# A change to a kernel

A Trainium2 kernel in raw Bass. Each change is traced through the code before it is run; then its result is given, and at the end why.

## The inputs

From the reference program:

~~~python
D_MODEL = 1024
BATCH = 1
SEQ = 2048
DEPTH = 1
CHUNK = 64
N_META = 16
Q_BLOCK = 128
MIX_WIDTH = D_MODEL
EPS = 1e-6
NEG = -1e30
DA_HEADS = 4
DA_WIDTH = MIX_WIDTH // 2
DA_V_DIM = DA_WIDTH // DA_HEADS
DA_HEAD_DIM = DA_V_DIM // 2
DA_QK = DA_HEADS * 2 * DA_HEAD_DIM
MLA_HEADS = 4
MLA_WIDTH = MIX_WIDTH - DA_WIDTH
MLA_V = MLA_WIDTH // MLA_HEADS
MLA_NOPE = 128
MLA_ROPE = 64
MLA_Q_RANK = D_MODEL // 4
MLA_KV_RANK = D_MODEL // 8
ROPE_THETA = 10000.0
IN_SIZES = (DA_QK, DA_QK, DA_WIDTH, MLA_Q_RANK, MLA_KV_RANK, MLA_ROPE)
IN_WIDTH = sum(IN_SIZES)
IN_SPLITS = tuple(int(s) for s in np.cumsum(IN_SIZES)[:-1])
D_FF = 4 * D_MODEL
kernel_name = "hymba_diffattn_mla_sandwich_block"
_drawn_inputs = setup_inputs
def setup_inputs(seed: int = 0) -> dict:
    key = jax.random.key(seed)
    ks = jax.random.split(key, 24)
    f32 = jnp.float32
    def nrm(k, shape, scale):
        return jax.random.normal(k, shape, f32) * scale
    def gain(k, shape):
        return 1.0 + 0.02 * jax.random.normal(k, shape, f32)
    return {
        "x": nrm(ks[0], (BATCH, SEQ, D_MODEL), 1.0),
        "meta_tokens": nrm(ks[1], (N_META, D_MODEL), 1.0),
        "g_attn_pre": gain(ks[2], (DEPTH, D_MODEL)),
        "w_in": nrm(ks[3], (DEPTH, D_MODEL, IN_WIDTH), D_MODEL ** -0.5),
        "da_lambda_q1": nrm(ks[4], (DEPTH, DA_HEAD_DIM), 0.1),
        "da_lambda_k1": nrm(ks[5], (DEPTH, DA_HEAD_DIM), 0.1),
        "da_lambda_q2": nrm(ks[6], (DEPTH, DA_HEAD_DIM), 0.1),
        "da_lambda_k2": nrm(ks[7], (DEPTH, DA_HEAD_DIM), 0.1),
        "g_da_sub": gain(ks[8], (DEPTH, DA_V_DIM)),
        "g_mla_q": gain(ks[9], (DEPTH, MLA_Q_RANK)),
        "w_mla_q_up": nrm(ks[10], (DEPTH, MLA_Q_RANK, MLA_HEADS * (MLA_NOPE + MLA_ROPE)), MLA_Q_RANK ** -0.5),
        "g_mla_kv": gain(ks[11], (DEPTH, MLA_KV_RANK)),
        "w_mla_kv_up": nrm(ks[12], (DEPTH, MLA_KV_RANK, MLA_HEADS * (MLA_NOPE + MLA_V)), MLA_KV_RANK ** -0.5),
        "w_o": nrm(ks[13], (DEPTH, MIX_WIDTH, D_MODEL), MIX_WIDTH ** -0.5),
        "g_attn_post": gain(ks[14], (DEPTH, D_MODEL)),
        "g_mlp_pre": gain(ks[15], (DEPTH, D_MODEL)),
        "w_ff1": nrm(ks[16], (DEPTH, D_MODEL, D_FF), D_MODEL ** -0.5),
        "w_ff2": nrm(ks[17], (DEPTH, D_FF, D_MODEL), D_FF ** -0.5),
        "g_mlp_post": gain(ks[18], (DEPTH, D_MODEL)),
    }
def setup_inputs(seed=0):
    import zlib
    import numpy as np
    out = dict(_drawn_inputs(seed))
    spreads = {}
    factors = {'g_da_sub': 26.389,
     'g_mla_q': 8.0,
     'g_mla_kv': 8.0,
     'g_attn_post': 10.396,
     'g_mlp_pre': 38.593,
     'g_mlp_post': 62.882,
     'da_lambda_k1': 4.626,
     'da_lambda_q2': 4.882}
    for name, (base, spread) in spreads.items():
        noise = np.random.default_rng([zlib.crc32(name.encode()), seed]).standard_normal(out[name].shape)
        drawn = base * np.exp(spread * noise) if base else spread * noise
        out[name] = __import__('jax').numpy.asarray(drawn.astype(out[name].dtype))
    for name, factor in factors.items():
        out[name] = (out[name] * factor).astype(out[name].dtype)
    return out
~~~

## The kernel

This version passes the check below. Parts that the changes do not touch are left out, as marked.

~~~python
import math
from contextlib import ExitStack
import numpy as np
import concourse.bass as bass
from concourse import mybir
F32 = mybir.dt.float32
F32R = mybir.dt.float32r
ALU = mybir.AluOpType
ACT = mybir.ActivationFunctionType
AX = mybir.AxisListType
P = 128
D = 1024
SEQ = 2048
META = 16
L = SEQ + META
CHUNK = 64
NT = SEQ // P
KD = D // P
# ... lines 19 to 21 left out
DA_H, DA_HD, DA_V = 4, 64, 128
# ... lines 23 to 50 left out
class Memory:
    def __init__(self, nc, ctx, used):
        self.nc, self.ctx, self.used, self.sems = nc, ctx, used, []
        ctx.callback(self.close)
# ... lines 55 to 58 left out
    def ps(self, name, cols=512):
        return self.ctx.enter_context(self.nc.psum_tensor(name, [P, cols], F32))
# ... lines 61 to 69 left out
class Projection:
    def __init__(self, mem):
        self.w_hi, self.w_lo = (mem.sb(f"w_{s}", [P, 2, KD * P], F32R) for s in ("hi", "lo"))
        self.o_hi, self.o_lo = (mem.sb(f"o_{s}", [P, L], F32R) for s in ("hi", "lo"))
        self.stored = [mem.sem(f"qk_stored{q}") for q in range(len(EVEN_CHUNKS))]
        self.w_hi_ready, self.w_lo_ready = mem.sem("cv_w_hi_ready"), mem.sem("cv_w_lo_ready")
# ... lines 76 to 78 left out
def in_proj(nc, io, scr, u_hi, u_lo, ident, g_col, eps, cv_w, up, shared):
    NM, NQ, FIRST, STEP = 2 * DA_W // P, len(EVEN_CHUNKS), 2, 2
# ... lines 81 to 83 left out
    w_hi, w_lo, o_hi, o_lo, stored = shared.w_hi, shared.w_lo, shared.o_hi, shared.o_lo, shared.stored
    with ExitStack() as ctx:
        mem = Memory(nc, ctx, io.used)
# ... lines 87 to 95 left out
        ps = [mem.ps(f"qk_ps{q}") for q in range(NQ - 1)] + [pt[0][:, 0:512]]
        const_loaded, eps_ready = mem.sem("ni_const_loaded"), mem.sem("ni_eps_ready")
# ... lines 98 to 102 left out
        w_gained, w_hi_ready, w_lo_ready = (mem.sem(f"qk_w_{s}") for s in ("gained", "hi_ready", "lo_ready"))
# ... lines 104 to 114 left out
        with nc.Block() as block:
# ... lines 116 to 292 left out
            def _(pe):
# ... lines 294 to 308 left out
                def product(m, u):
                    pe.wait_ge(w_lo_ready, m + 1)
                    for q, (c0, n) in enumerate(EVEN_CHUNKS):
                        if isinstance(m, int) and m == FIRST:
                            pe.wait_ge(lo_ready, NQ * FIRST - (1 if q == 0 else 0))
                        else:
                            pe.wait_ge(lo_ready, NQ * (m - 1) + q + 1)
                        sums(ps[q], u, c0, n)
# ... lines 317 to 339 left out
def cv_proj(nc, io, scr, u_hi, u_lo, ident, g_col, eps, cv_w, up, shared):
    W = CV_W
    NP = 4
    with ExitStack() as ctx:
        mem = Memory(nc, ctx, io.used)
        w_hi = [shared.w_hi, mem.sb("cv_w_hi", [P, 2, KD * P], F32R)]
        w_lo = [shared.w_lo, mem.sb("cv_w_lo", [P, 2, KD * P], F32R)]
# ... lines 347 to 355 left out
        ps = [mem.ps(f"cv_ps{i}") for i in range(2)]
        pt = [mem.ps(f"cv_pt{i}") for i in range(2)]
        w_loaded, w_gained = mem.sem("cv_w_loaded"), mem.sem("cv_w_gained")
        w_hi_ready, w_lo_ready = shared.w_hi_ready, shared.w_lo_ready
# ... lines 360 to 368 left out
        with nc.Block() as block:
# ... lines 370 to 507 left out
            def _(pe):
                def product(m):
                    c0, rows = TILES[m % N]
                    if m >= N + 2:
                        pe.wait_ge(v_copied, m - 1 - N)
                    elif m >= 2:
                        pe.wait_ge(cn_ready, m - 1)
                    for k in range(KD):
                        if m % N == 0 and k % KP == 0:
                            pe.wait_ge(w_lo_ready, NP * (m // N) + k // KP + 1)
                        for i, (a, w) in enumerate(((u_hi, w_hi), (u_hi, w_lo), (u_lo, w_hi))):
                            t = pe.matmul(ps[m % 2][0:rows, :], a[:, k, c0:c0 + rows], quarter_of(w, k // KP)[:, k % KP],
                                          start=(k == 0 and i == 0), stop=(k == KD - 1 and i == 2))
                        if m == N - 1 and k % KP == KP - 1 and k < KD - 1:
                            t.then_inc(w_read, 1)
                    t.then_inc(sums_ready, 1)
# ... lines 524 to 541 left out
WQ = NQF + 2 * NR
# ... lines 543 to 558 left out
        to = up.q_raw[:, k]
# ... lines 560 to 572 left out
def mla_up(nc, io, scr, ident, up, ahead):
    KQ = QR // P
    NPC = SEQ // 512
    with ExitStack() as ctx:
        mem = Memory(nc, ctx, io.used)
# ... lines 578 to 587 left out
        w_hi = mem.sb("mu_w_hi", [P, KQ, WQ], F32R)
        w_lo = mem.sb("mu_w_lo", [P, KQ, WQ], F32R)
        trig = mem.sb("mu_trig", [P, 2, SEQ])
        rot = mem.sb("mu_rot", [P, 2, 2, 512])
        NB = 8
        ps = [mem.ps(f"mu_ps{i}") for i in range(NB)]
# ... lines 594 to 612 left out
        bank, first_banks = 0, []
# ... lines 614 to 625 left out
        def cols(piece):
# ... lines 627 to 639 left out
        with nc.Block() as block:
# ... lines 641 to 678 left out
            def _(act):
                act.wait_ge(up.gained, KQ)
                act.activation(w_hi[:, :, NQF:WQ], q_raw[:, :, NQF:WQ], ACT.Copy).then_inc(rope_w_hi, 1)
                for i, (kind, *_) in enumerate(jobs):
                    if i in WO_AT:
                        part = WO_AT[i]
                        act.wait_ge(wo_loaded, 16 * part + 16)
                        if part:
                            act.preload_act_table_set("natural_log_exp_and_others")
                            act.wait_ge(sums_ready, jobs.index(("vo", 1, 1)) + 1)
# ... lines 689 to 697 left out
            def _(dve):
                dve.wait_ge(rope_w_hi, 1)
                dve.tensor_tensor(w_lo[:, :, NQF:WQ], q_raw[:, :, NQF:WQ], f32(w_hi[:, :, NQF:WQ]), ALU.subtract).then_inc(rope_w_lo, 1)
                for i, (kind, *args) in enumerate(jobs):
# ... lines 702 to 704 left out
                    if kind in ("turn", "fold"):
                        hi, lo = folded(i)
                        dve.wait_ge(fold_hi_ready, folds.index(i) + 1)
                        dve.tensor_tensor(lo, at(i)[:, :], f32(hi), ALU.subtract).then_inc(taken["dve"], 1)
                    elif kind == "rope":
# ... lines 710 to 714 left out
                        for part in range(2):
                            dve.tensor_tensor(rot[:, r % 2, part], ps[(first_banks[i] + part) % NB][:, :],
                                              trig[:, part, cols(args[0])], ALU.mult).then_inc(rot_ready, 1)
# ... lines 718 to 722 left out
            def _(pe):
# ... lines 724 to 728 left out
                def made(job):
                    pe.wait_ge(taken["dve"], taken_by[jobs.index(job)])
                for i, (kind, *args) in enumerate(jobs):
# ... lines 732 to 748 left out
                    elif kind == "vo":
                        h, half = args
# ... lines 751 to 795 left out
def load_q(sp, scr, ahead, h, g):
    for j, src in enumerate((scr.qk_hi, scr.qk_lo)):
        sp.dma_start(f32(ahead.q[64 * j:64 * j + 64, g % 2]),
                     by_component(src, h, slice(META + 512 * g, META + 512 * g + 512))).then_inc(ahead.q_loaded[g % 2], 16)
def load_first_head(sp, io, scr, ahead, g):
    c0, n = KEY_PIECES[g]
    cols, back_cols = slice(c0, c0 + n), slice(L - c0 - n, L - c0)
    if g < 2:
        load_q(sp, scr, ahead, 0, g)
    for j, src in enumerate((scr.qk_hi, scr.qk_lo)):
        for half in range(2):
            sp.dma_start(f32(ahead.keys[half * 64:half * 64 + 64, j::2, cols]),
                         by_component(src, DA_H, cols)).then_inc(ahead.start_loaded[g], 16)
    sp.dma_start(ahead.bias[:, back_cols], io.bias[0, :, back_cols]).then_inc(ahead.start_loaded[g], 16)
def load_latent_q(sp, scr, ahead, h, pair, u, g):
    cols, q_raw = slice(512 * g, 512 * g + 512), f32(ahead.q[:, g % 2])
    sp.dma_start(q_raw[:, 0], flat(scr.mq[ds(h, 1), :, cols])).then_inc(ahead.latent_q_loaded[g % 2], 16)
    for half in range(2):
        sp.dma_start(q_raw[64 * half:64 * half + 64, 1],
                     flat(scr.mqr[ds(pair, 1), u * 64:u * 64 + 64, cols])).then_inc(ahead.latent_q_loaded[g % 2], 16)
class LatentStart:
    def __init__(self, nc, mem, ctx, da_ctx):
        right = lambda ctx, name, shape, dt=F32: aligned(nc, ctx, name, shape, dt, side="right")
        self.o_out = right(ctx, "o_out", [P, 2, 512])
        with ExitStack() as place:
            self.second = right(place, "da_second", [P, 2, L])
        self.qs = right(ctx, "ml_qs", [P, 2, 3, 512], F32R)
        right(da_ctx, "da_second_rest", [P, 2 * L + -2 * L % P - 6 * 512])
        self.q_hi_ready, self.q_split = mem.sem("ml_q_hi_ready"), mem.sem("ml_q_split")
def attention(nc, io, scr, ident, ahead, latent):
    H = DA_H
# ... lines 827 to 829 left out
    with ExitStack() as ctx:
        mem = Memory(nc, ctx, io.used)
# ... lines 832 to 848 left out
        NSB = 4
        ps_s = [mem.ps(f"da_ps_s{i}") for i in range(NSB)]
# ... lines 851 to 940 left out
            return [("product" if t < tiles_of(g) else "out", b, g) + ((t,) if t < tiles_of(g) else ())
                    for b, g in groups for t in range(tiles_of(g) + 1)]
# ... lines 943 to 958 left out
        def first_tile(g, t):
            return max(0, t - 1 - 4 * g)
# ... lines 961 to 967 left out
        with nc.Block() as block:
            @block.sync
            def _(sp):
                def load_keys(h, u):
                    for j, src in enumerate((scr.qk_hi, scr.qk_lo)):
                        for half in range(2):
                            sp.dma_start(f32(keys[u][half * 64:half * 64 + 64, j::2, :]),
                                         by_component(src, h + DA_H, slice(0, L))).then_inc(keys_loaded[u], 16)
# ... lines 976 to 981 left out
                def load_v(h, g):
                    cols = ds(h * P, P)
                    sp.dma_start(v[:, 4 * g:4 * g + 4, :],
                                 scr.v[META + 512 * g:META + 512 * g + 512, cols].rearrange("(t p) n -> p t n", p=P)).then_inc(v_loaded[g], 16)
                    if g == 0:
                        sp.dma_start(v_meta[:, :], scr.v[0:META, cols]).then_inc(v_loaded[g], 16)
# ... lines 988 to 992 left out
                def head(h, pair, u):
                    first, last = isinstance(h, int) and h == 0, isinstance(h, int) and h == H - 1
# ... lines 995 to 1139 left out
            def _(pe):
# ... lines 1141 to 1156 left out
                def turn(h, g, t, u, **at):
# ... lines 1158 to 1162 left out
                    elif not (isinstance(h, int) and h == 0):
                        pe.wait_ge(copied, NKT * (h - 1) + last_user(n, NTB) + 1)
                    for b in range(first_tile(g, t), 4):
                        m = pe.transpose(ps_t[n % NTB][0:rows_of, P * b:P * b + P], row(4 * g + b, u)[:, k0:k0 + rows_of], ident[:, :])
                    m.then_inc(pT_ready, 1)
                def product(h, g, t, **at):
                    n, rows_of = kt_base[g] + t, key_cols(t)[1]
                    pe.wait_ge(copied, NKT * h + n + 1)
                    if t == 0:
                        pe.wait_ge(v_loaded[0], 32 * (h + 1))
                        if not (isinstance(h, int) and h == 0 and g == 0):
                            pe.wait_ge(o_copied, NG * h + g)
                    elif t % 4 == 1 and t > 1:
                        pe.wait_ge(v_loaded[t // 4], 16 * (h + 1))
                    c0 = P * first_tile(g, t)
                    pe.matmul(ps_o[:, c0:512], v_meta[:, :] if t == 0 else v[:, t - 1], pT[0:rows_of, n % NPT, c0:512],
# ... lines 1179 to 1185 stand in the diff
        self.qs, self.o_out = latent.qs, latent.o_out
        self.q_hi_ready, self.q_split = latent.q_hi_ready, latent.q_split
        self.y = self.v_raw[:, 0:2 * KD].rearrange("p (u k) t -> p u k t", u=2)
        first = self.qs[:, :, :, :].rearrange("p a b n -> p (a b n)")
        self.y_hi, self.y_lo, self.y_hi_second = (first[:, D * i:D * i + D].rearrange("p (k t) -> p k t", k=KD) for i in range(3))
        self.w_hi, self.w_lo = ([wide[:, k, D * i:D * i + D] for k in range(self.W_AHEAD)] for i in range(2))
        self.y_loaded = [mem.sem(f"mo_y_loaded{u}") for u in range(2)]
        self.w_loaded = [mem.sem(f"mo_w_loaded{v}") for v in range(4)]
        self.w_gained, self.w_hi_ready, self.w_lo_ready = (mem.sem(f"mo_{s}") for s in ("w_gained", "w_hi_ready", "w_lo_ready"))
        self.sq_ready, self.mean_ready, self.log_ready, self.rstd_ready, self.normed = (
# ... lines 1196 to 1201 stand in the diff
def load_mix_y(sp, scr, mix, t, u):
    sp.dma_start(mix.y[:, u], scr.yT[:, :, ds(t * P, P)].rearrange("f p t -> p f t")).then_inc(mix.y_loaded[u], 16)
def latent_attention(nc, io, scr, ident, work, ahead, mix):
    H = MLA_H
    NG = NT // 4
    scale = MLA_SCALE
    with ExitStack() as ctx:
        mem = Memory(nc, ctx, io.used)
# ... lines 1210 to 1228 left out
        NSB = 4
        ps_s = [mem.ps(f"ml_ps_s{i}") for i in range(NSB)]
# ... lines 1231 to 1309 left out
            return [("product" if t < tiles_of(g) else "out", b, g) + ((t,) if t < tiles_of(g) else ())
                    for b, g in groups for t in range(tiles_of(g) + 1)]
# ... lines 1312 to 1331 left out
        def first_tile(g, t):
            return max(0, t - 1 - 4 * g)
        def last_user(n, slots):
            return max(a for a in range(NKT) if a % slots == n)
        with nc.Block() as block:
            @block.sync
            def _(sp):
# ... lines 1339 to 1366 left out
                sp.dma_start(work[:, :, :], io.w_o[0, 0:DA_W, :].rearrange("(k p) n -> p k n", p=P)).then_inc(w_o_loaded, 16)
# ... lines 1368 to 1375 left out
                sp.wait_ge(o_stored[0], 16 * (2 * (H - 1) + 1))
                sp.wait_ge(v_split, NG + 1)
# ... lines 1378 to 1386 stand in the diff
                    hold(pool, inv_ready, NT * h + i + 1)
                    pool.tensor_scalar(row(i, u), row(i, u), inv[:, i % 2:i % 2 + 1], 1.0, ALU.mult, ALU.mult).then_inc(probs_ready, 1)
# ... lines 1389 to 1395 left out
                for k in range(DA_H):
                    pool.tensor_scalar(work[:, k], work[:, k], g_sub[:, 1:2], 1.0, ALU.mult, ALU.mult).then_inc(mix.w_gained, 1)
            @block.scalar
            def _(act):
# ... lines 1400 to 1403 left out
                def high(h, g, t, **at):
                    n, c0, rows_of = kt_base[g] + t, P * first_tile(g, t), key_cols(t)[1]
# ... lines 1406 to 1435 left out
                def split_w(k):
                    act.wait_ge(mix.w_gained, k + 1)
                    act.activation(mix.w_hi[k], work[:, k], ACT.Copy).then_inc(mix.w_hi_ready, 1)
                def last_high(h, g, t, **at):
# ... lines 1440 to 1445 left out
                    if t == 6:
                        act.wait_ge(mix.mean_ready, 1)
                        act.activation(y_rstd, ps_s[0][:, :], ACT.Ln, bias=eps[:, :]).then_inc(mix.log_ready, 1)
                        act.wait_ge(mix.log_ready, 1)
                        act.activation(y_rstd, y_rstd, ACT.Exp, scale=-0.5).then_inc(mix.rstd_ready, 1)
# ... lines 1451 to 1461 stand in the diff
                    i, k0, w = chunks[n]
                    g = i // 4
# ... lines 1464 to 1473 left out
                    dve.tensor_tensor_reduce(out=row(i, u)[:, k0:k0 + w], in0=ps_s[n % NSB][:, 0:w],
# ... lines 1475 to 1498 left out
                def split_q(h, g, **at):
# ... lines 1500 to 1503 left out
                    lower = slice(ROPE, 2 * ROPE)
# ... lines 1505 to 1508 left out
                def split_w(k):
                    dve.wait_ge(mix.w_hi_ready, k + 1)
                    dve.tensor_tensor(mix.w_lo[k], work[:, k], f32(mix.w_hi[k]), ALU.subtract).then_inc(mix.w_lo_ready, 1)
                def last_low(h, g, t, **at):
# ... lines 1513 to 1516 left out
                                          ALU.mult).then_inc(mix.normed, 1)
# ... lines 1518 to 1528 stand in the diff
                    i, k0, w = chunks[n]
# ... lines 1530 to 1536 left out
                    cols = slice(P * b, P * b + P)
                    q_hi, q_lo, q_rope = (qs[:, g % 2, j, cols] for j in range(3))
# ... lines 1539 to 1541 left out
                    for j, (q, k) in enumerate(pairs):
                        m = pe.matmul(ps_s[n % NSB][:, 0:w], q, k, start=j == 0, stop=j == len(pairs) - 1)
# ... lines 1544 to 1555 left out
                def product(h, g, t, **at):
                    n, rows_of = kt_base[g] + t, key_cols(t)[1]
                    pe.wait_ge(lo_copied, NKT * h + n + 1)
                    if t == 0:
                        if not (first_head(h) and g == 0):
                            pe.wait_ge(o_copied, NG * h + g)
                    if first_head(h) and (t == 0 or t % 4 == 1):
                        pe.wait_ge(v_split, 2 + max(0, t - 1) // 4)
                    c0 = P * first_tile(g, t)
                    at_v = NT if t == 0 else t - 1
                    terms = [(v, p[0:rows_of, n % NPT, c0:512]) for v, p in ((v_hi, pT_hi), (v_lo, pT_hi), (v_hi, pT_lo))]
                    for j, (v, p) in enumerate(terms):
                        m = pe.matmul(ps_o[:, c0:512], v[0:rows_of, at_v], p, start=t == 0 and j == 0,
                                      stop=t == tiles_of(g) - 1 and j == 2)
                    m.then_inc(pv_done, 1)
                def last_turn(h, g, t, u, **at):
                    turn(h, g, t, u, **at)
                    if t == 4:
                        pe.wait_ge(mix.sq_ready, 1)
# ... lines 1575 to 1580 stand in the diff
KINDS = ("p1", "p5", "p6", "p3", "p7", "p2", "p4")
SUMS = {"p5": 0, "p6": 1, "p7": 2, "p4": 3}
# ... lines 1583 to 1587 left out
def quarter(io, scr, g, rows, cols):
    if g < FF1_GROUPS:
        c0 = 1024 * g + 512 * cols
        return scr.u[:, KH * rows:KH * rows + KH, c0:c0 + 512]
    r0 = 1024 * (g - FF1_GROUPS) + 512 * rows
    return io.w_ff2[0, r0:r0 + 512, 512 * cols:512 * cols + 512].rearrange("(k p) n -> p k n", p=P)
# ... lines 1594 to 1597 left out
class Ring:
    JOBS = {2: 1, 6: 2, 10: 3, 19: 4, 23: 5}
    def __init__(self, nc, mem):
        self.tile = [mem.sb(f"ring{i}", [P, KH, 512]) for i in range(3)]
        self.loaded = [mem.sem(f"ring_loaded{i}") for i in range(3)]
        self.t_made, self.t_stored = mem.sem("ring_t_made"), mem.sem("ring_t_stored")
        order = [("sum", 0), ("moving", 0)]
        order += [("sum", g) for n, g in self.JOBS.items() if n < GROUPS[0]] + [("moving", 1)]
        order += [("sum", g) for n, g in self.JOBS.items() if n > GROUPS[0]]
        order += [("moving", g) for g in range(FF1_GROUPS, len(GROUPS))]
        self.count, loads = {}, [0, 0, 0]
        for what, g in order:
            names = ([("sum", g, i) for i in range(4)] if what == "sum" else
                     [("moving", g, kind) for kind in (KINDS if g else ("p3", "p2", "p4"))])
            for name in names:
                slot = self.slot(*name)
                loads[slot] += 1
                self.count[name] = loads[slot]
        self.sum_order = [g for what, g in order if what == "sum"]
    def slot(self, what, g, name):
        return (0, 1, 2, 0)[name] if what == "sum" else (len(KINDS) * g + KINDS.index(name)) % 3
    def of(self, g, kind):
        return self.tile[self.slot("moving", g, kind)][:, :, :]
    def load(self, sp, source, *name):
        slot = self.slot(*name)
        sp.dma_start(self.tile[slot][:, :, :], source).then_inc(self.loaded[slot], 16)
    def wait_loaded(self, engine, *name):
        engine.wait_ge(self.loaded[self.slot(*name)], 16 * self.count[name])
    def sums_before(self, g):
        return 4 * self.sum_order.index(g)
def load_first_quarters(sp, io, scr, ring, g):
    for i, place in enumerate(((0, 0), (0, 1), (1, 1))):
# ... lines 1630 to 1656 left out
def stationary_tiles(nc, mem):
    raw = Arrays()
    raw.tile = mem.sb("st_raw", [P, 2, 2, KD, P])
    raw.loaded = [mem.sem(f"st_raw_loaded{u}") for u in range(2)]
    return raw
def load_stationary(sp, io, scr, raw, n):
    u, g = n % 2, group_of(n)
    at = n - first_of(g)
    for r in range(2):
# ... lines 1666 to 1668 left out
        else:
            m0 = KD * (g - FF1_GROUPS)
# ... lines 1671 to 1677 stand in the diff
            self.st_hi[k], self.st_lo[k] = (mem.sb(f"ff_st_{s}_{k}", [P, KH, P], F32R) for s in ("hi", "lo"))
        self.mv_hi_ready, self.mv_lo_ready, self.st_hi_ready, self.st_lo_ready, self.sum_made, self.product_done = (
            mem.sem(f"ff_{s}") for s in ("mv_hi_ready", "mv_lo_ready", "st_hi_ready", "st_lo_ready", "sum_made", "product_done"))
        self.pieces = mem.sb("ff_pieces", [P, 8 * 512])
# ... lines 1682 to 1688 stand in the diff
    def more_moving(self, wide):
        for i, k in enumerate(KINDS[2:4]):
            self.mv_hi[k], self.mv_lo[k] = (wide[:, 2 * i + j, 0:4 * 512].rearrange("p (k n) -> p k n", k=KH) for j in range(2))
    def sums(self):
        return {"p5": self.ps_r[:, :], "p6": self.ps_m[0][:, 512:D], "p7": self.ps_m[1][:, 0:512], "p3": self.ps_m[1][:, 512:D]}
    def wait_stored(self, engine, *which):
        for sems in which:
            for sem in sems:
                engine.wait_ge(sem, 16 * NT // 2)
def mix_out(nc, io, scr, work, ident, ring, raw, early, mix):
    with ExitStack() as ctx:
        mem = Memory(nc, ctx, io.used)
        xres, hn = work[:, 0:2], work[:, 2:4]
        w_hi, w_lo = (had + [rest[:, k] for k in range(KD - len(had))] for had, rest in
                      ((had, mem.sb(f"mo_w_{s}", [P, KD - len(had), D], F32R)) for s, had in (("hi", mix.w_hi), ("lo", mix.w_lo))))
# ... lines 1704 to 1706 left out
        y_hi, y_lo = [mix.y_hi, mix.y_hi_second], [mix.y_lo, mem.sb("mo_y_lo", [P, KD, P], F32R)[:, :, :]]
# ... lines 1708 to 1713 left out
        ps_r, ps_m = early.ps_r, early.ps_m
        ps_t = mem.ps("mo_ps_t", D)
        const_loaded, const_set = mem.sem("mo_const_loaded"), mem.sem("mo_const_set")
        w_loaded, w_hi_ready, w_lo_ready, y_loaded = mix.w_loaded, mix.w_hi_ready, mix.w_lo_ready, mix.y_loaded
        x_loaded = [mem.sem(f"mo_x_loaded{u}") for u in range(2)]
        sq_ready, mean_ready, y_log_ready, y_rstd_ready, y_normed = mix.sq_ready, mix.mean_ready, mix.log_ready, mix.rstd_ready, mix.normed
        y_hi_ready, y_lo_ready, mix_ready = mix.y_hi_ready, mix.y_lo_ready, mem.sem("mo_mix_ready")
# ... lines 1721 to 1737 left out
        with nc.Block() as block:
            @block.sync
            def _(sp):
                def load_x(t, u):
                    sp.dma_start(xres[:, u], flat(io.x[:, ds(t * P, P), :])).then_inc(x_loaded[u], 16)
                def store_u(t, u):
# ... lines 1744 to 1751 stand in the diff
                for t in range(2):
                    sp.wait_ge(w_lo_ready, t + 5)
                    load_x(t, t)
                for n in range(2):
                    load_stationary(sp, io, scr, raw, n)
                def body(s, u, nth, prep, post, first):
                    if not post:
                        return
                    if prep:
                        hold(sp, y_lo_ready, s - 1)
                        load_mix_y(sp, scr, mix, s, u)
                    if isinstance(s, int) and s == FIRST_SUM + 4:
                        store_sum(sp, scr, ring, 0, "p5")
                    if isinstance(s, int) and s == FIRST_SUM + 5:
# ... lines 1766 to 1774 left out
                    cols = ds((s - 2) * P, P)
                    hold(sp, h_ready, s - 1)
                    sp.dma_start(io.out[0, cols, :], h[:, u]).then_inc(h_stored[u], 16)
# ... lines 1778 to 1804 left out
            def _(act):
                act.wait_ge(const_set, 2)
                def split_w(k):
                    if k >= 4:
                        act.wait_ge(w_loaded[k % 4], 16)
                    act.activation(w_hi[k], work[:, k % 4], ACT.Copy).then_inc(w_hi_ready, 1)
# ... lines 1811 to 1814 left out
                def rstd(src, s, u, at):
# ... lines 1816 to 1818 left out
                    act.activation(stat[:, u, at + 1:at + 2], stat[:, u, at:at + 1], ACT.Ln, bias=eps[:, :], scale=1.0 / D).then_inc(stat_step, 1)
                    act.wait_ge(stat_step, n + 2)
                    act.activation(stat[:, u, at + 2:at + 3], stat[:, u, at + 1:at + 2], ACT.Exp, scale=-0.5).then_inc(stat_step, 1)
                def body(s, u, nth, prep, post, first):
                    if post:
                        act.wait_ge(mix_ready, s - 1)
# ... lines 1825 to 1835 left out
                    if prep:
# ... lines 1837 to 1841 left out
                        act.activation(y_hi[u], y[:, u], ACT.Copy).then_inc(y_hi_ready, 1)
# ... lines 1843 to 1845 left out
                    if isinstance(s, int) and s == FIRST_SUM + 2:
                        ring.wait_loaded(act, "sum", 0, 0)
                        split_moving("p1", ring.tile[0][:, :, :])
                        act.wait_ge(raw.loaded[0], 32)
# ... lines 1850 to 1863 left out
            def _(dve):
                def split_w(k):
                    dve.wait_ge(w_hi_ready, k + 1)
                    dve.tensor_tensor(w_lo[k], work[:, k % 4], f32(w_hi[k]), ALU.subtract).then_inc(w_lo_ready, 1)
                def split_moving(kind, src):
                    dve.wait_ge(early.mv_hi_ready, KINDS.index(kind) + 1)
                    dve.tensor_tensor(early.mv_lo[kind][:, :, :], src, f32(early.mv_hi[kind][:, :, :]),
                                      ALU.subtract).then_inc(early.mv_lo_ready, 1)
                def split_stationary(kind, src):
                    dve.wait_ge(early.st_hi_ready, KINDS.index(kind) + 1)
                    dve.tensor_tensor(early.st_lo[kind][:, :, :], src, f32(early.st_hi[kind][:, :, :]),
                                      ALU.subtract).then_inc(early.st_lo_ready, 1)
                def body(s, u, nth, prep, post, first):
                    if post:
# ... lines 1878 to 1883 stand in the diff
                        dve.wait_ge(x_loaded[u], 16 * nth)
                        dve.wait_ge(post_ready, s - 1)
                        dve.tensor_tensor(h[:, u], h[:, u], xres[:, u], ALU.add).then_inc(h_ready, 1)
                    if prep:
# ... lines 1888 to 1891 left out
                        dve.tensor_tensor(y_lo[u], y[:, u], f32(y_hi[u]), ALU.subtract).then_inc(y_lo_ready, 1)
                    if isinstance(s, int) and s == FIRST_SUM + 2:
                        split_moving("p1", ring.tile[0][:, :, :])
                        split_stationary("p1", raw.tile[:, 0, 0, 0:KH])
                    for i in range(4):
                        if isinstance(s, int) and s == SUM_AT[i]:
                            make_sum(dve, ring, 0, i)
                    if isinstance(s, int) and s == FIRST_SUM + 3:
                        split_moving("p5", ring.tile[0][:, :, :])
                    a11, a12, a21, a22 = (raw.tile[:, 0, r, KH * i:KH * i + KH] for r in range(2) for i in range(2))
                    if isinstance(s, int) and s == NT:
                        dve.wait_ge(raw.loaded[0], 32)
# ... lines 1904 to 1907 left out
                    if isinstance(s, int) and s == NT + 1:
# ... lines 1909 to 1912 left out
                    if post:
                        dve.wait_ge(hT_ready, s - 1)
                        if not (isinstance(s, int) and s == 2):
                            dve.wait_ge(u_stored[1 - u], 16 * (nth - 1 + u))
                        dve.tensor_tensor(u_out, ps_t[:, :].rearrange("p (k t) -> p k t", k=KD),
                                          g_pre[:, :].unsqueeze(2).broadcast_to([P, KD, P]), ALU.mult).then_inc(u_ready, 1)
# ... lines 1919 to 1938 stand in the diff
                    for k in range(KH):
                        for i, (w, a) in enumerate(((early.st_hi, early.mv_hi), (early.st_hi, early.mv_lo), (early.st_lo, early.mv_hi))):
                            m = pe.matmul(bank, w[kind][:, k], a[kind][:, k], start=k == 0 and i == 0, stop=k == KH - 1 and i == 2,
                                          skip_group_check=True)
                    m.then_inc(early.product_done, 1)
                def body(s, u, nth, prep, post, first):
                    has_product = not isinstance(s, int) or 1 <= s <= NT
                    if has_product:
# ... lines 1947 to 1958 stand in the diff
                        first_product("p5", ps_m[0][:, 0:512])
                    if post:
                        pe.wait_ge(hn_ready, s - 1)
                        if not (isinstance(s, int) and s == 2):
# ... lines 1963 to 1967 left out
def mlp(nc, io, scr, ring, raw, early, wide):
# ... lines 1969 to 1971 left out
    with ExitStack() as ctx:
        mem = Memory(nc, ctx, io.used)
# ... lines 1974 to 2026 left out
        def nth(n, first=0):
# ... lines 2028 to 2038 left out
        def piece_place(out, name, n):
            row, half = int(name[1]) - 1, int(name[2]) - 1
# ... lines 2041 to 2044 left out
        def stationary(kind, u):
            if kind in ps_sum:
                return ps_sum[kind][:, :].rearrange("p (k c) -> p k c", k=KH)
            row, half = {"p1": (0, 0), "p2": (0, 1), "p4": (1, 1)}[kind]
            return raw.tile[:, u, row, KH * half:KH * half + KH]
        with nc.Block() as block:
            @block.sync
            def _(sp):
# ... lines 2053 to 2088 left out
                def middle(n):
# ... lines 2090 to 2104 left out
                    if n == SUMMED + 1:
                        sp.wait_ge(mv_lo_ready, all_made)
                        sp.dma_start(g_post, io.g_mlp_post.broadcast_to([P, D]).rearrange("p (h n) -> p h n", h=2)).then_inc(gain_loaded, 16)
# ... lines 2108 to 2167 left out
            def _(act):
                def split(kind, n):
                    if kind in ps_sum:
                        act.wait_ge(sum_made, sum_count("p3", n))
                    else:
                        act.wait_ge(raw.loaded[n % 2], 2 * nth(n))
# ... lines 2174 to 2184 left out
                def take(kind, n, tile, bank, taken, free=None):
# ... lines 2186 to 2188 left out
                    act.activation(tile, bank[:, :], ACT.Copy).then_inc(taken, 1)
# ... lines 2190 to 2194 left out
                def squares(n, names):
                    u = n % 2
                    act.wait_ge(mv_lo_ready, all_made)
                    for name in names:
                        row, half = int(name[1]) - 1, int(name[2]) - 1
# ... lines 2200 to 2208 left out
                        act.activation(junk[:, PIECES.index(name), :], piece[name][u], ACT.Square,
                                       accum_out=sq[:, u, half, row:row + 1]).then_inc(sq_ready, 1)
                def rstd(n, r0, r1):
# ... lines 2212 to 2215 left out
                    act.activation(stat[:, u, 1, r0:r1], stat[:, u, 0, r0:r1], ACT.Ln, bias=eps[:, :], scale=1.0 / D).then_inc(log_ready, 1)
# ... lines 2217 to 2264 left out
            def _(dve):
                def made_sums(n):
                    u = n % 2
                    dve.wait_ge(raw.loaded[u], 2 * nth(n))
# ... lines 2269 to 2305 left out
                def scale(n, names, r0, r1):
# ... lines 2307 to 2309 left out
                    for name in names:
                        row, half = int(name[1]) - 1, int(name[2]) - 1
# ... lines 2312 to 2378 left out
            def _(pe):
                def product(kind, n, bank, start, stop):
                    pe.wait_ge(st_lo_ready, split_count(kind, n))
                    if n == first_of(group_of(n)):
                        pe.wait_ge(mv_lo_ready, moving_count(kind, group_of(n)))
                    for k in range(KH):
                        for i, (w, a) in enumerate(((st_hi, mv_hi), (st_hi, mv_lo), (st_lo, mv_hi))):
                            m = pe.matmul(bank[:, :], w[kind][:, k], a[kind][:, k], start=start and k == 0 and i == 0,
                                          stop=stop and k == KH - 1 and i == 2, skip_group_check=True)
                    m.then_inc(product_done, 1)
# ... lines 2389 to 2422 left out
def build(nc, ins, out):
    io, scr = Arrays(), Arrays()
# ... lines 2425 to 2429 left out
     scr.acc) = (nc.dram_tensor(f"scr_{n}", s, F32).ap() for n, s in SCRATCH.items())
    with ExitStack() as ctx:
        mem = Memory(nc, ctx, io.used)
        ident = mem.sb("ident", [P, P])
        ctx.enter_context(nc.sbuf_tensor("right_edge", [P, 88], F32, side="right"))
# ... lines 2435 to 2449 left out
        with ExitStack() as mix_ctx:
            mix_mem = Memory(nc, mix_ctx, io.used)
            with ExitStack() as da_ctx:
                latent = LatentStart(nc, mix_mem, mix_ctx, da_ctx)
                attention(nc, io, scr, ident, ahead, latent)
            clear_used(nc, io.used)
            work = aligned(nc, mix_ctx, "work", [P, DA_H, D], side="right")
# ... lines 2457 to 2463 stand in the diff
            mix_out(nc, io, scr, work, ident, ring, raw, early, mix)
        mlp(nc, io, scr, ring, raw, early, wide)
# ... lines 2466 to 2500 left out
~~~

## The check

Each version is built for the chip and then run in the instruction-level simulator with its race detector on. The run must end, and the outputs must be finite and agree with the reference within bounds. A version can fail by a data race, a semaphore race, a deadlock, NaN or inf, wrong values, a read of memory that it has not written, or a refusal by the build. The simulator fills memory that was never written with NaN and refuses most reads of bytes that still belong to an earlier tile.

## Change 1, to the kernel above

~~~diff
--- before.py
+++ after.py
@@ -1179,7 +1179,7 @@
                               start=t == 0, stop=t == tiles_of(g) - 1).then_inc(pv_done, 1)
                 heads(pe, {"chunk": scores, "turn": turn, "product": product})
 class MixStart:
-    W_AHEAD, W_IN_WALK = 4, 2
+    W_AHEAD = 4
     def __init__(self, nc, mem, ctx, wide, latent):
         right = lambda name, shape, dt=F32: aligned(nc, ctx, name, shape, dt, side="right")
         self.v_raw = right("ml_v_raw", [P, NT + 1, P])
@@ -1196,6 +1196,13 @@
             mem.sem(f"mo_y_{s}") for s in ("sq", "mean", "log", "rstd", "normed"))
         self.y_hi_ready, self.y_lo_ready = mem.sem("mo_y_hi_ready"), mem.sem("mo_y_lo_ready")
         self.o_stored = [mem.sem(f"ml_o_stored{u}") for u in range(2)]
+        with ExitStack() as place:
+            place.enter_context(nc.psum_tensor("mix_ps_filler", [P, D], F32))
+            self.ps_m0 = place.enter_context(nc.psum_tensor("ff_ps_m0", [P, D], F32))
+    def three_terms(self, pe, bank, y, w, k, cols):
+        for i, (a, b) in enumerate(((0, 0), (0, 1), (1, 0))):
+            m = pe.matmul(bank, y[a][:, k], w[b][:, cols], start=k == 0 and i == 0, stop=k == KD - 1 and i == 2, skip_group_check=True)
+        return m
 def load_mix_w(sp, scr, work, mix, k):
     sp.wait_ge(mix.w_lo_ready, k - 3)
     sp.dma_start(work[:, k % 4], scr.w_vo[k - DA_H]).then_inc(mix.w_loaded[k % 4], 16)
@@ -1378,9 +1385,10 @@
                 for t in range(2):
                     load_mix_y(sp, scr, mix, t, t)
                 store(H - 1, 2)
-                for k in range(4, 4 + mix.W_IN_WALK):
+                for k in range(4, KD - 1):
                     load_mix_w(sp, scr, work, mix, k)
                 store(H - 1, 3)
+                load_mix_w(sp, scr, work, mix, KD - 1)
             @block.gpsimd
             def _(pool):
                 def scaled(h, i, u, **at):
@@ -1451,11 +1459,10 @@
                     if t == 9:
                         act.wait_ge(mix.normed, 1)
                         act.activation(mix.y_hi, mix.y[:, 0], ACT.Copy).then_inc(mix.y_hi_ready, 1)
-                    if t in (11, 14):
-                        split_w((11, 14).index(t))
+                    for k in range(mix.W_AHEAD):
+                        if t == (11, 14, 16, 16)[k]:
+                            split_w(k)
                 heads(act, {"exp": exp, "turn": high, "out": out, "split_q": split_q, "split_next_q": split_next_q, "split_v": split_v}, {"turn": last_high})
-                for k in range(mix.W_IN_WALK, mix.W_AHEAD):
-                    split_w(k)
             @block.vector
             def _(dve):
                 def chunk(h, n, pair, u):
@@ -1518,11 +1525,10 @@
                     if t == 10:
                         dve.wait_ge(mix.y_hi_ready, 1)
                         dve.tensor_tensor(mix.y_lo, mix.y[:, 0], f32(mix.y_hi), ALU.subtract).then_inc(mix.y_lo_ready, 1)
-                    if t in (12, 15):
-                        split_w((12, 15).index(t))
+                    for k in range(mix.W_AHEAD):
+                        if t == (12, 15, 16, 16)[k]:
+                            split_w(k)
                 heads(dve, {"chunk": chunk, "scale": invert, "turn": low, "split_q": split_q, "split_next_q": split_next_q, "split_v": split_v}, {"turn": last_low})
-                for k in range(mix.W_IN_WALK, mix.W_AHEAD):
-                    split_w(k)
             @block.tensor
             def _(pe):
                 def scores(h, n, pair, u):
@@ -1575,6 +1581,10 @@
                         pe.wait_ge(scores_read, NCH * H)
                         pe.matmul(ps_s[0][:, :], ones, sq, start=True, stop=True).then_inc(mix.mean_ready, 1)
                 heads(pe, {"chunk": scores, "turn": turn, "product": product}, {"turn": last_turn})
+                pe.wait_ge(mix.y_lo_ready, 1)
+                for k in range(mix.W_AHEAD):
+                    pe.wait_ge(mix.w_lo_ready, k + 1)
+                    mix.three_terms(pe, mix.ps_m0[:, 0:512], (mix.y_hi, mix.y_lo), (mix.w_hi[k], mix.w_lo[k]), k, slice(0, 512))
 GROUPS = (16, 16, 8, 8, 8, 8)
 FF1_GROUPS = 2
 KH = KD // 2
@@ -1671,7 +1681,7 @@
             src = scr.hid[2 * at + r, :, m0:m0 + KD, :]
         sp.dma_start(raw.tile[:, u, r], src).then_inc(raw.loaded[u], 16)
 class First:
-    def __init__(self, nc, mem):
+    def __init__(self, nc, mem, mix):
         self.mv_hi, self.mv_lo, self.st_hi, self.st_lo = {}, {}, {}, {}
         for k in KINDS[:2]:
             self.mv_hi[k], self.mv_lo[k] = (mem.sb(f"ff_mv_{s}_{k}", [P, KH, 512], F32R) for s in ("hi", "lo"))
@@ -1682,7 +1692,8 @@
         self.h_stored, self.u_stored = ([mem.sem(f"ff_{s}_stored{u}") for u in range(2)] for s in ("h", "u"))
         self.ps_x = mem.ps("ff_ps_x0")
         self.ps_r = mem.ps("ff_ps_r")
-        self.ps_m = [mem.ps(f"ff_ps_m{i}", D) for i in range(2)]
+        mem.ps("ff_ps_m0_place", D)
+        self.ps_m = [mix.ps_m0, mem.ps("ff_ps_m1", D)]
     def more_stationary(self, nc, ctx):
         for k in KINDS[2:4]:
             self.st_hi[k], self.st_lo[k] = (aligned(nc, ctx, f"ff_st_{s}_{k}", [P, KH, P], F32R) for s in ("hi", "lo"))
@@ -1744,8 +1755,6 @@
                     hold(sp, u_ready, t + 1)
                     sp.dma_start(scr.u[:, :, ds(t * P, P)], u_out).then_inc(u_stored[u], 16)
                 sp.dma_start(g_pre[:, :], io.g_mlp_pre).then_inc(const_loaded, 16)
-                for k in range(4 + mix.W_IN_WALK, KD):
-                    load_mix_w(sp, scr, work, mix, k)
                 for sem in mix.o_stored:
                     sp.wait_ge(sem, 16 * 2 * MLA_H)
                 sp.dma_start(g_post, io.g_attn_post.broadcast_to([P, D])).then_inc(const_loaded, 16)
@@ -1878,6 +1887,8 @@
                         if not first:
                             dve.wait_ge(h_stored[u], 16 * (nth - 1))
                             dve.wait_ge(hn_ready, s - 3)
+                        else:
+                            dve.wait_ge(const_loaded, 32)
                         dve.wait_ge(stat_step, 6 * (s - 2) + 3)
                         dve.scalar_tensor_tensor(out=h[:, u], in0=ps_m[u][:, :], scalar=stat[:, u, 2:3], in1=g_post[:, :],
                                                  op0=ALU.mult, op1=ALU.mult).then_inc(post_ready, 1)
@@ -1919,20 +1930,20 @@
                     if isinstance(s, int) and s == 0:
                         for k in range(mix.W_AHEAD, KD):
                             split_w(k)
-                dve.wait_ge(const_loaded, 32)
                 steps(dve, body)
             @block.tensor
             def _(pe):
                 pe.wait_ge(const_set, 2)
-                def product(s, u, half):
+                def product(u, half, blocks=range(KD)):
                     cols = slice(512 * half, 512 * half + 512)
-                    for k in range(KD):
-                        if isinstance(s, int) and s == 1 and half == 0:
-                            pe.wait_ge(w_lo_ready, k + 1)
-                        for i, (a, w) in enumerate(((y_hi, w_hi), (y_hi, w_lo), (y_lo, w_hi))):
-                            m = pe.matmul(ps_m[1 - u][:, cols], a[1 - u][:, k], w[k][:, cols],
-                                          start=k == 0 and i == 0, stop=k == KD - 1 and i == 2)
+                    for k in blocks:
+                        m = mix.three_terms(pe, ps_m[1 - u][:, cols], (y_hi[1 - u], y_lo[1 - u]), (w_hi[k], w_lo[k]), k, cols)
                     return m
+                def first_tile():
+                    product(1, 1, range(mix.W_AHEAD))
+                    for k in range(mix.W_AHEAD, KD):
+                        pe.wait_ge(w_lo_ready, k + 1)
+                        product(1, 0, (k,))
                 def first_product(kind, bank):
                     pe.wait_ge(early.mv_lo_ready, KINDS.index(kind) + 1)
                     pe.wait_ge(early.st_lo_ready, KINDS.index(kind) + 1)
@@ -1947,12 +1958,16 @@
                         pe.wait_ge(y_lo_ready, s)
                         if not isinstance(s, int) or s >= 3:
                             pe.wait_ge(post_ready, s - 2)
-                        product(s, u, 0)
+                        if isinstance(s, int) and s == 1:
+                            first_tile()
+                        else:
+                            product(u, 0)
                     if prep:
                         pe.wait_ge(sq_ready, s + 1)
                         pe.matmul(ps_r[:, :], ones[:, :], sq[:, :], start=True, stop=True).then_inc(mean_ready, 1)
                     if has_product:
-                        product(s, u, 1).then_inc(mix_ready, 1)
+                        first = isinstance(s, int) and s == 1
+                        product(u, 1, range(mix.W_AHEAD, KD) if first else range(KD)).then_inc(mix_ready, 1)
                     if isinstance(s, int) and s == NT + 1:
                         first_product("p1", early.ps_x[:, :])
                         pe.wait_ge(post_ready, NT - 1)
@@ -2457,7 +2472,7 @@
             mix = MixStart(nc, mix_mem, mix_ctx, wide, latent)
             latent_attention(nc, io, scr, ident, work, ahead, mix)
             ahead_ctx.close()
-            ring, raw, early = Ring(nc, mem), stationary_tiles(nc, mem), First(nc, mem)
+            ring, raw, early = Ring(nc, mem), stationary_tiles(nc, mem), First(nc, mem, mix)
             early.more_moving(wide)
             with ExitStack() as place:
                 early.more_stationary(nc, place)
~~~

### Trace

1. Hunks in order.
 - `MixStart`: drops `W_IN_WALK`. Allocates and frees PSUM `mix_ps_filler` (D columns) and `ff_ps_m0` (D columns), and adds `three_terms`.
 - `latent_attention` sync: loads blocks 4 to 6 before `store(H - 1, 3)` and block 7 after it, into `work[:, k % 4]`.
 - Scalar and vector: `split_w` 2 and 3 move to t = 16 of the last walk, out of the tail.
 - Tensor: a tail adds blocks 0 to 3 of tile 0, half 0, into `mix.ps_m0[:, 0:512]`.
 - `First`: takes `mix`, allocates `ff_ps_m0_place`, and uses `mix.ps_m0` as `ps_m[0]`.
 - `mix_out`: the sync engine loses its loads, the vector wait `const_loaded, 32` moves into `body`, and the PE's first tile is split up. `build` passes `mix`.

2. Which banks does `ps_m0` hold? D fp32 columns are 4096 bytes, two banks. `MixStart` is built after `attention` has returned and closed its `ExitStack`. `mla_up` earlier takes `NB = 8` one-bank tensors, so no outer context holds PSUM. The filler gets banks 0 and 1, and `ff_ps_m0` gets 2 and 3. In `First`, `ff_ps_x0` takes 0, `ff_ps_r` 1, `ff_ps_m0_place` 2-3 and `ff_ps_m1` 4-5; `mo_ps_t` takes 6-7. That is 8 banks, and the placeholder covers exactly the bytes of `ps_m0`, so no later tensor lands there. The tensor names are distinct.

3. Who else uses banks 2 and 3 in `latent_attention`? The first printed PSUM allocation there is `ps_s = [mem.ps(f"ml_ps_s{i}") ...]` with `NSB = 4`, giving banks 0 to 3. `ps_m0[:, 0:512]` is then the bank of `ps_s[2]`. The lines before it are left out; nothing printed places another bank first. Could a vector read of scores still run when the PE writes there? At t == 4 `last_turn` does `pe.wait_ge(scores_read, NCH * H)`, the total over all heads, so every score is read. The tail also waits for `mix.y_lo_ready` 1, made by the vector engine at t == 10. The scalar engine's read of `ps_s[0]` is in bank 0, which the Trainium skill's PSUM page treats as clear of bank 2. The last `out` reads `ps_o`, outside the four score banks. No collision follows.

4. Are t = 16 and its splits reached? `product` stops at `t == tiles_of(g) - 1`, and `first_tile` is `max(0, t - 1 - 4 * g)`. For g = 3, t = 0 is the meta tile and t = 1..16 are the sixteen key tiles, so the walk ends at 16. The tuple `(11, 14, 16, 16)` gives k = 0 at 11, 1 at 14, then 2 and 3 at 16. The vector tuple `(12, 15, 16, 16)` gives four increments of `w_lo_ready`, in order k = 0..3, matching the PE waits 1, 2, 3, 4.

5. Can t = 16 deadlock? The scalar engine waits for `w_gained` 3 and 4. The pool raises these in one loop over `DA_H` with no wait between trips, and t = 11 already needed the first. The vector engine waits for `w_hi_ready` 3 and 4 from the scalar engine. The PE turn for t = 16 precedes the scalar and vector work on it, and the PE tail comes after all PE work. The last `out` follows on the scalar engine and needs `pv_done`, which needs the vector copy of t = 16, placed ahead of its split. No cycle.

6. The sync queue. Block 6 waits for `w_lo_ready` 3 (k - 3), then `store(H - 1, 3)` runs, then block 7 waits for 4. None of the walk's engines waits on these: `w_loaded` is awaited in `split_w` for k >= 4, inside `mix_out`. `store(H - 1, 3)` is merely delayed. Each `w_loaded[v]` gets one DMA of 16, so `wait_ge(w_loaded[k % 4], 16)` stays exact. Overwriting `work[:, 2]` waits for the third low part, which read `work[:, 2]` and follows the high part that did too. Blocks 6 and 7 come from `scr.w_vo`, the tensor blocks 4 and 5 were already read from in this phase.

7. Do the splits of blocks 2 and 3 overwrite something live in `wide[:, 2]` or `wide[:, 3]`? Before, they followed the scalar engine's last `out`; now they precede it. `wide` is not itself an argument of `latent_attention`; beside the views `mix.w_hi` and `mix.w_lo`, it could only be shared through `ahead`, whose printed members are keys, q and bias, all score operands. By the transpose of t = 16 every score is read. The probability rows are also finished once that transpose is done. Of the attention's own data, what lives on afterwards is pT, v and `o_out`, and no printed line puts those in `wide`. The layout of `wide` is left out, so a residual doubt stays.

8. Written bits over the tail and `first_tile`. In the tail, k = 0, i = 0 has `start=True` on bank 2; the other eleven matmuls add. In `mix_out`, s = 1 has u = 1, so `ps_m[1 - u]` is `ps_m0` and `y_hi[0]`, `y_lo[0]` are `mix.y_hi`, `mix.y_lo`, the same operands. `product(1, 1, range(4))` starts bank 3 at k = 0. Blocks 4 to 7 then add to bank 2, with `stop` at k = 7. The mean matmul goes to `ps_r`, bank 1, and the last call adds blocks 4 to 7 to bank 3. The Trainium skill's PSUM page says a `first_mm` clears one bank only, so neither sum is cleared by the other or by the mean. Each half receives 8 × 3 terms exactly once.

9. Waits for the first tile. Blocks 0 to 3 were waited for by the PE in the earlier block; blocks 4 to 7 wait for `w_lo_ready` 5 to 8 before half 0, and half 1 of those blocks follows. For s >= 2 all blocks are ready. `mix_ready` is incremented by the last matmul of half 1; the skill states that matmuls complete in program order, so half 0 is finished too.

10. The moved `const_loaded` wait. Readers on the vector engine are `g_post` in the `scalar_tensor_tensor` and `g_pre` in the `u_out` product, both in `post`. At s = 2, `first` must hold, since the other branch would wait for `hn_ready` -1; the new `else` waits 32 ahead of both reads. The two DMAs add exactly 32.

11. Did the old wait also order writes against the outgoing `o_out` stores? The sync engine still waits for `mix.o_stored` before loading `g_post`. At s = 0 and 1 the vector engine writes y parts and `w_lo`; `o_out` belongs to `mix_ctx`, so fresh allocations do not reuse it. Tile loads from `scr.yT` after tile 1 remain behind those waits. The x loads wait for `w_lo_ready` 5 and 6, after blocks 4 and 5 left `work[:, 0:2]`; `work[:, 2:4]` becomes `hn` only after `mix_ready`, which follows `w_lo_ready` 8.

12. Operands: `three_terms` takes F32R `[P, 128]` stationary and `[P, 512]` moving slices into one 2 KiB bank, legal. `skip_group_check` is already a keyword of `matmul` here.

13. Weighing: no fault is established. The riskiest new access is the PE tail's write into the bank of `ps_s[2]`, closed by `pe.wait_ge(scores_read, NCH * H)`. The main remaining doubt is the unseen placement of `wide`. Forecast: the version passes.

Verdict before the run: it passes the check (chance of passing: 86 in 100).

### Result

The version passed the check. It also gave the right result on a Trainium2 chip.

## Why change 1 passed

A near version read memory that it had not written, or went out of bounds:

~~~text
RuntimeError: Attempt to read data for psum tensor ff_ps_m0 (id: 37) accessed memory that's potentially conflicting with
  - ml_ps_s2 (line 60, 
~~~

From that version to this one:

~~~diff
--- before.py
+++ after.py
@@ -1197,4 +1197,7 @@
         self.y_hi_ready, self.y_lo_ready = mem.sem("mo_y_hi_ready"), mem.sem("mo_y_lo_ready")
         self.o_stored = [mem.sem(f"ml_o_stored{u}") for u in range(2)]
+        with ExitStack() as place:
+            place.enter_context(nc.psum_tensor("mix_ps_filler", [P, D], F32))
+            self.ps_m0 = place.enter_context(nc.psum_tensor("ff_ps_m0", [P, D], F32))
     def three_terms(self, pe, bank, y, w, k, cols):
         for i, (a, b) in enumerate(((0, 0), (0, 1), (1, 0))):
@@ -1582,5 +1585,5 @@
                 for k in range(mix.W_AHEAD):
                     pe.wait_ge(mix.w_lo_ready, k + 1)
-                    mix.three_terms(pe, ps_s[2][:, :], (mix.y_hi, mix.y_lo), (mix.w_hi[k], mix.w_lo[k]), k, slice(0, 512))
+                    mix.three_terms(pe, mix.ps_m0[:, 0:512], (mix.y_hi, mix.y_lo), (mix.w_hi[k], mix.w_lo[k]), k, slice(0, 512))
 GROUPS = (16, 16, 8, 8, 8, 8)
 FF1_GROUPS = 2
@@ -1679,5 +1682,5 @@
         sp.dma_start(raw.tile[:, u, r], src).then_inc(raw.loaded[u], 16)
 class First:
-    def __init__(self, nc, mem):
+    def __init__(self, nc, mem, mix):
         self.mv_hi, self.mv_lo, self.st_hi, self.st_lo = {}, {}, {}, {}
         for k in KINDS[:2]:
@@ -1690,5 +1693,6 @@
         self.ps_x = mem.ps("ff_ps_x0")
         self.ps_r = mem.ps("ff_ps_r")
-        self.ps_m = [mem.ps(f"ff_ps_m{i}", D) for i in range(2)]
+        mem.ps("ff_ps_m0_place", D)
+        self.ps_m = [mix.ps_m0, mem.ps("ff_ps_m1", D)]
     def more_stationary(self, nc, ctx):
         for k in KINDS[2:4]:
@@ -2469,5 +2473,5 @@
             latent_attention(nc, io, scr, ident, work, ahead, mix)
             ahead_ctx.close()
-            ring, raw, early = Ring(nc, mem), stationary_tiles(nc, mem), First(nc, mem)
+            ring, raw, early = Ring(nc, mem), stationary_tiles(nc, mem), First(nc, mem, mix)
             early.more_moving(wide)
             with ExitStack() as place:
~~~

The change starts tile 0's output sum inside `latent_attention` and finishes it in `mix_out`, so a PSUM partial sum must outlive the score tensors whose bank it uses.

What keeps it right is that one tensor object serves both phases. `MixStart` makes `mix_ps_filler` and then `ff_ps_m0`, each D fp32 columns, two banks. The tail writes `mix.ps_m0[:, 0:512]`. `First` reserves the same place with `ff_ps_m0_place` and sets `self.ps_m = [mix.ps_m0, ...]`, so `mix_out` adds to and reads the very tensor that the tail wrote.

The near version wrote the same four blocks through `ps_s[2][:, :]` and made a new `ff_ps_m0` in `First`. Its message says that a read of `ff_ps_m0` met memory "potentially conflicting with" `ml_ps_s2`: the bytes still belonged to the earlier tensor. That also shows that `ml_ps_s2` and `ff_ps_m0` share memory. The rule comes from the message and the stated check, not from a skill page.

The reuse of the score bank is safe in time: `pe.wait_ge(scores_read, NCH * H)` at t == 4 precedes the tail. The accumulation holds because the start flag is set only at k = 0, once per bank, and the PSUM page says `first_mm` clears one bank.

The trace in hindsight. The forecast was right. Steps 2, 3 and 8 decided it: placement, the `scores_read` wait and one start per bank. Step 8 came close to the near version's fault but did not ask which tensor owns the bytes; step 1 gave the identity of `ps_m[0]` without naming that risk.

Recounted: 2 + 2 banks in `MixStart`; 1 + 1 + 2 + 2 + 2 = 8 in `mix_out`; 8 × 3 terms per half; `w_lo_ready` 1 to 4 in the tail, 5 to 8 after it. 

Step 3 placed `ps_s[2]` in bank 2 past left-out lines; the message confirms that it overlaps `ff_ps_m0`. Step 7 rested on the unseen layout of `wide`; the pass settles that doubt for this run. The chip result was also right.

To carry over. When a PSUM sum is begun in one phase and finished in another, check that both phases use the same tensor object, that its place stays reserved in the later phase, and that the last read of the bank's earlier tensor is waited for before the first write.
